# A change to a kernel

A Trainium2 kernel in Tile for eight cores. Each change is traced through the code before it is run; then its result is given, and at the end why.

## The inputs

From the reference program:

~~~python
D_MODEL = 1024
BATCH = 1
SEQ = 256
DEPTH = 1
ATTN_HEADS = 8
ATTN_WIDTH = D_MODEL // 2
ATTN_HEAD_DIM = ATTN_WIDTH // ATTN_HEADS
MLSTM_HEADS = 4
MLSTM_WIDTH = D_MODEL - ATTN_WIDTH
MLSTM_HEAD_DIM = MLSTM_WIDTH // MLSTM_HEADS
IN_COLS = 3 * ATTN_WIDTH + 2 * MLSTM_WIDTH
CONV_WIDTH = 4
MLSTM_CHUNK = 64
MOBA_BLOCK = 256
MOBA_TOPK = 3
MOBA_QCHUNK = 32
D_FF = ((8 * D_MODEL // 3 + 127) // 128) * 128
N_MOD = 9
EPS = 1e-6
kernel_name = 'hymba_moba_mlstm_macaron_adaln'
_first_inputs = setup_float32
_narrow_inputs = setup_float32
~~~

The reference program's inputs, by name, type and shape, before any split over the cores:

~~~text
x: bfloat16 [1, 256, 1024]
c: bfloat16 [1, 1024]
w_ada: bfloat16 [1, 1024, 9216]
b_ada: bfloat16 [1, 9216]
ffn1_norm: bfloat16 [1, 1024]
ffn1_w_gate: bfloat16 [1, 1024, 2816]
ffn1_w_up: bfloat16 [1, 1024, 2816]
ffn1_w_down: bfloat16 [1, 2816, 1024]
mix_norm: bfloat16 [1, 1024]
w_in: bfloat16 [1, 1024, 2560]
conv_w: bfloat16 [1, 4, 512]
conv_b: bfloat16 [1, 512]
w_q_m: bfloat16 [1, 4, 128, 128]
w_k_m: bfloat16 [1, 4, 128, 128]
w_v_m: bfloat16 [1, 4, 128, 128]
w_if: bfloat16 [1, 1536, 8]
b_if: bfloat16 [1, 8]
mlstm_norm: bfloat16 [1, 512]
mlstm_skip: bfloat16 [1, 512]
attn_norm: bfloat16 [1, 512]
w_out: bfloat16 [1, 1024, 1024]
ffn2_norm: bfloat16 [1, 1024]
ffn2_w_gate: bfloat16 [1, 1024, 2816]
ffn2_w_up: bfloat16 [1, 1024, 2816]
ffn2_w_down: bfloat16 [1, 2816, 1024]
final_norm: bfloat16 [1024]
~~~

## The kernel

This version passes the check below.

~~~python
import math
from concourse import bass, mybir
BF = mybir.dt.bfloat16
FH = mybir.dt.float16
F32 = mybir.dt.float32
I32 = mybir.dt.int32
AF = mybir.ActivationFunctionType
ALU = mybir.AluOpType
AX = mybir.AxisListType
ET = mybir.EngineType
ALL = ("core_a", "core_b", "hbm")
HEAD = ("core_a", "core_b")
EPS = 1e-6
PIECES = ((0, 4), (4, 6), (6, 8))
def input_shard_spec():
    return {
        "x": (None, ALL, None),
        "c": (None, ALL),
        "w_ada": (None, ALL, None),
        "ffn1_w_gate": (None, None, ALL),
        "ffn1_w_up": (None, None, ALL),
        "ffn1_w_down": (None, ALL, None),
        "ffn2_w_gate": (None, None, ALL),
        "ffn2_w_up": (None, None, ALL),
        "ffn2_w_down": (None, ALL, None),
        "conv_w": (None, None, HEAD),
        "conv_b": (None, HEAD),
        "w_q_m": (None, HEAD, None, None),
        "w_k_m": (None, HEAD, None, None),
        "w_v_m": (None, HEAD, None, None),
        "w_if": (None, HEAD, None),
        "mlstm_norm": (None, HEAD),
        "mlstm_skip": (None, HEAD),
    }
def kernel(tc, ins, outs):
    nc = tc.nc
    G = [list(range(8))]
    V, S, PE, GP, SP = nc.vector, nc.scalar, nc.tensor, nc.gpsimd, nc.sync
    def after(dma, ev):
        tc.add_manual_dep(dma.ins, ev.ins.name, mybir.DependencyInfo(mybir.DependencyClass.Sync, mybir.DependencyReason.DATA), reason="load order")
    with (
        tc.sbuf_pool(name="sb", bufs=1) as sb,
        tc.psum_pool(name="pa", bufs=8) as pa,
    ):
        def ps(name):
            return pa.tile([128, 512], F32, name=name, tag="a")
        def pst(name, dt=BF):
            return pa.tile([128, 1024], dt, name=name, tag="a")
        def T(name, shape, dt=F32):
            return sb.tile(list(shape), dt, name=name)
        ag1 = T("ag1", [128, 8, 16])
        ag2 = T("ag2", [128, 8, 8])
        ag3 = T("ag3", [128, 8, 16])
        ag4 = T("ag4", [128, 8, 32])
        h1a = [T(f"h1{h}", [128, 8, 128], FH) for h in "ab"]
        r1 = [T(f"r1{i}", [128, 8, 32 * (b - a)], BF) for i, (a, b) in enumerate(PIECES)]
        h2a = [T(f"h2{h}", [128, 8, 128], FH) for h in "ab"]
        gr = T("gr", [128, 8, 4])
        mixar = T("mixar", [128, 4, 32], BF)
        mixmr = T("mixmr", [128, 8, 32], BF)
        h3a = [T(f"h3{h}", [128, 8, 128], BF) for h in "ab"]
        r2 = [T(f"r2{i}", [128, 8, 32 * (b - a)], BF) for i, (a, b) in enumerate(PIECES)]
        yall = [T(f"yall{h}", [32, 8, 256], BF) for h in "abcd"]
        shared = [ag1, ag2, ag3, ag4, *h1a, *r1, *h2a, gr, mixar, mixmr, *h3a, *r2, *yall]
        ct = T("ct", [128, 1], BF)
        ada = T("ada", [128, 9216], BF)
        rows = T("rows", [80, 128], BF)
        wg1, wu1, wg2, wu2 = (T(n, [128, 8, 352], BF) for n in ("wg1", "wu1", "wg2", "wu2"))
        wd1, wd2 = (T(n, [128, 3, 1024], BF) for n in ("wd1", "wd2"))
        win = T("win", [128, 8, 448], BF)
        woa = T("woa", [128, 4, 1024], BF)
        wom = T("wom", [128, 4, 1024], BF)
        xown = T("xown", [32, 1024], BF)
        wqkv = T("wqkv", [128, 3, 128], BF)
        rows2 = T("rows2", [31, 128], BF)
        an = T("an", [128, 4], BF)
        wif = T("wif", [128, 3, 8], BF)
        bif = T("bif", [1, 8], BF)
        with (
            tc.collective(replica_groups=G, shared_outs=[t[:] for t in shared], sems=len(shared)) as cc,
            tc.manual_schedule(engines={ET.PE, ET.Activation, ET.DVE, ET.Pool, ET.SP}),
        ):
            sems = dict(zip([id(t) for t in shared], cc.sems))
            def exchange(dst, src, repeat=None, rearrange=None, sizes=None):
                kw = dict(repeat=repeat) if repeat else dict(rearrange=rearrange)
                s = sems[id(dst)]
                n = cc.remote_dma_broadcast_einops(dst[:], src, remote_sem=s, sizes=sizes, **kw)
                cc.wait_inc(s, n, acquire=[dst[:]])
            def allgather(dst, src):
                exchange(dst, src, repeat="R p f -> S p R f")
            def alltoall(dst, src):
                exchange(dst, src, rearrange="R p S f -> S p R f")
            wa = ins["w_ada"][0]
            def ld(dst, src, ev=None, eng=SP):
                d = eng.dma_start(out=dst, in_=src)
                if ev is not None:
                    after(d, ev)
                return d
            def kp(src):
                return src.rearrange("(k p) f -> p k f", p=128)
            def ld_ada(c0, c1, ev=None):
                ld(ada[:, c0 * 128:c1 * 128], wa[:, c0 * 128:c1 * 128], ev)
            def ld_down(dst, src, ev=None):
                ld(dst[:, 0:2, :], kp(src[0][0:256, :]), ev)
                ld(dst[0:96, 2, :], src[0][256:352, :], ev)
            S.preload_act_table_set("natural_log_exp_and_others")
            ld_ada(0, 16)
            ld(ct[:], ins["c"][0].rearrange("(p o) -> p o", o=1), eng=S)
            ld(xown[:], ins["x"][0])
            ld(rows[0:72, :], ins["b_ada"][0].rearrange("(r f) -> r f", f=128), eng=S)
            ld(rows[72:80, :], ins["ffn1_norm"][0].rearrange("(r f) -> r f", f=128), eng=S)
            wgs, wus = kp(ins["ffn1_w_gate"][0]), kp(ins["ffn1_w_up"][0])
            ld(wg1[:, 0:4], wgs[:, 0:4])
            ld(wif[:], ins["w_if"][0].rearrange("(w p) g -> p w g", p=128))
            ld(wu1[:, 0:2], wus[:, 0:2])
            ident = T("ident", [128, 128], BF)
            identh = T("identh", [128, 128], FH)
            identf = T("identf", [128, 128])
            onesb = T("onesb", [128, 128], BF)
            onesf = T("onesf", [128, 256])
            tri = T("tri", [128, 256])
            ntri = T("ntri", [128, 256])
            mask = T("mask", [128, 256], BF)
            maskT = T("maskT", [128, 384], BF)
            xm = T("xm", [128, 260], FH)
            nonesb = T("nonesb", [1, 128], BF)
            trib = T("trib", [128, 256], BF)
            ntrib = T("ntrib", [128, 256], BF)
            vm = T("vm", [128, 2, 129], BF)
            zrow = T("zrow", [1, 256])
            epst = T("epst", [128, 1])
            lneps = T("lneps", [128, 1])
            dummy = T("dummy", [128, 256], BF)
            V.memset(dummy[:], 0.0)
            GP.memset(ident[:], 0.0)
            GP.affine_select(ident[:], ident[:], pattern=[[1, 128]], compare_op=ALU.not_equal, fill=1.0, base=0, channel_multiplier=-1)
            V.memset(epst[:], EPS)
            V.memset(lneps[:], math.log(EPS))
            V.memset(onesb[:], 1.0)
            V.memset(onesf[:], 1.0)
            V.memset(mask[:], 0.0)
            V.memset(maskT[:], 0.0)
            V.memset(xm[:, 0:4], 0.0)
            V.memset(vm[:, :, 128:129], 1.0)
            V.memset(zrow[:], 0.0)
            V.memset(nonesb[:], -1.0)
            V.memset(ntri[:], -1.0)
            GP.affine_select(tri[:], onesf[:], pattern=[[1, 256]], compare_op=ALU.is_ge, fill=0.0, base=0, channel_multiplier=-1)
            GP.affine_select(ntri[:], ntri[:], pattern=[[1, 256]], compare_op=ALU.is_ge, fill=0.0, base=0, channel_multiplier=-1)
            GP.affine_select(mask[:, 128:256], mask[:, 128:256], pattern=[[-1, 128]], compare_op=ALU.is_ge, fill=-1e30, base=0, channel_multiplier=1)
            GP.affine_select(maskT[:, 0:128], maskT[:, 0:128], pattern=[[1, 128]], compare_op=ALU.is_ge, fill=-1e30, base=0, channel_multiplier=-1)
            GP.affine_select(maskT[:, 256:384], maskT[:, 256:384], pattern=[[1, 128]], compare_op=ALU.is_ge, fill=-1e30, base=0, channel_multiplier=-1)
            V.tensor_copy(identh[:], ident[:])
            V.tensor_copy(identf[:], ident[:])
            V.tensor_copy(trib[:], tri[:])
            V.tensor_copy(ntrib[:], ntri[:])
            def warm(n):
                p = ps("warm")
                for _ in range(n):
                    PE.matmul(p[:, 0:256], lhsT=dummy[:, 0:128], rhs=dummy[:], start=True, stop=True)
            def rsqrt(nm, src, scale, shape):
                x, y = T(nm + "x", shape), T(nm + "y", shape)
                S.activation(x[:], src, AF.Ln, scale=scale, bias=epst[0:shape[0], :])
                S.activation(y[:], x[:], AF.Exp, scale=-0.5)
                return y
            mods = T("mods", [128, 72])
            cons = T("cons", [128, 80])
            def ada_mm(c0, c1, nm, copy):
                p = ps(nm + "p")
                n = c1 - c0
                for j in range(n):
                    PE.matmul(p[:, j:j + 1], lhsT=ada[:, (c0 + j) * 128:(c0 + j + 1) * 128], rhs=ct[:], start=True, stop=True)
                snd = T(nm + "s", [128, n])
                return copy(snd[:], p[:, 0:n]), snd
            def ada_piece(c0, c1, dst, nm, copy):
                e, snd = ada_mm(c0, c1, nm, copy)
                allgather(dst, snd[:])
                return e
            def ada_sum(c0, c1, src, nm):
                t = T(nm + "t", [128, c1 - c0])
                V.tensor_reduce(t[:], src[:].rearrange("p r c -> p c r"), axis=AX.X, op=ALU.add)
                V.tensor_tensor(mods[:, c0:c1], t[:], cons[:, c0:c1], ALU.add)
            def norm_scale(nm, sc_col, norm):
                t = T(nm, [128, 8])
                V.scalar_tensor_tensor(t[:], in0=mods[:, sc_col:sc_col + 8], scalar=1.0, in1=norm, op0=ALU.add, op1=ALU.mult)
                return t
            ss = T("ss", [32, 2])
            junk = T("junk", [32, 1024], BF)
            warm(12)
            S.activation(junk[:, 0:384], xown[:, 0:384], AF.Square, accum_out=ss[:, 0:1])
            V.scalar_tensor_tensor(junk[:, 384:1024], in0=xown[:, 384:1024], scalar=1.0, in1=xown[:, 384:1024], op0=ALU.mult, op1=ALU.mult, accum_out=ss[:, 1:2])
            ev1, ad1s = ada_mm(0, 16, "ad1", S.copy)
            allgather(ag1, ad1s[:])
            ld(wg1[:, 4:8], wgs[:, 4:8], ev1)
            for j, n in enumerate(("w_q_m", "w_k_m", "w_v_m")):
                ld(wqkv[:, j, :], ins[n][0, 0])
            ld(wu1[:, 2:4], wus[:, 2:4])
            V.tensor_tensor(ss[:, 0:1], ss[:, 0:1], ss[:, 1:2], ALU.add)
            rst = rsqrt("n1", ss[:, 0:1], 1.0 / 1024, [32, 1])
            S.preload_act_table_set("silu_and_others")
            warm(4)
            tpc = pst("consT")
            PE.transpose(tpc[:, 0:80], rows[:], ident[0:80, 0:80])
            V.tensor_copy(cons[:], tpc[:, 0:80])
            dg1 = T("dg1", [32, 32], FH)
            V.tensor_scalar(dg1[:], identh[0:32, 0:32], rst[:, 0:1], None, op0=ALU.mult)
            warm(4)
            xT = [ps("xTa"), ps("xTb")]
            for k in range(8):
                PE.matmul(xT[(k // 2) % 2][:, k * 32:(k + 1) * 32], lhsT=xown[:, k * 128:(k + 1) * 128], rhs=dg1[:], start=True, stop=True)
            warm(9)
            ada_sum(0, 16, ag1, "ad1")
            A1 = norm_scale("A1", 8, cons[:, 72:80])
            for h in range(2):
                o = T(f"n1h{h}", [128, 128], FH)
                for k in range(4 * h, 4 * h + 4):
                    src = xT[(k // 2) % 2][:, k * 32:(k + 1) * 32]
                    dst = o[:, (k % 4) * 32:(k % 4) * 32 + 32]
                    if k % 4 < 2:
                        V.tensor_scalar(dst, src, A1[:, k:k + 1], mods[:, k:k + 1], op0=ALU.mult, op1=ALU.add)
                    else:
                        evh = S.activation(dst, src, AF.Identity, scale=A1[:, k:k + 1], bias=mods[:, k:k + 1])
                allgather(h1a[h], o[:])
            ld(wu1[:, 4:8], wus[:, 4:8], evh)
            ld_ada(16, 24, evh)
            ld_down(wd1, ins["ffn1_w_down"], evh)
            def chunk(t, k):
                return t[k // 4][:, :, (k % 4) * 32:(k % 4) * 32 + 32]
            FT = ((0, 128), (128, 128), (256, 96))
            def ffn(nm, rhs, wg, wu, wd, gcol, recv, mid=None, post=None):
                act = T(nm + "act", [128, 3, 256], BF)
                sg = T(nm + "sg", [128, 3, 256])
                hg = T(nm + "hg", [128, 8])
                pg = [ps(nm + "pg") for _ in FT]
                for i, (f0, fs) in enumerate(FT):
                    for k in range(4):
                        PE.matmul(pg[i][0:fs, 0:256], lhsT=wg[:, k, f0:f0 + fs], rhs=rhs(k), start=k == 0, stop=False)
                for i, (f0, fs) in enumerate(FT):
                    for k in range(4, 8):
                        PE.matmul(pg[i][0:fs, 0:256], lhsT=wg[:, k, f0:f0 + fs], rhs=rhs(k), start=False, stop=k == 7)
                    S.activation(sg[0:fs, i, :], pg[i][0:fs, 0:256], AF.Silu)
                S.preload_act_table_set("natural_log_exp_and_others")
                for i, (f0, fs) in enumerate(FT):
                    pu = ps(nm + "pu")
                    for k in range(8):
                        PE.matmul(pu[0:fs, 0:256], lhsT=wu[:, k, f0:f0 + fs], rhs=rhs(k), start=k == 0, stop=k == 7)
                    V.tensor_tensor(act[0:fs, i, :], sg[0:fs, i, :], pu[0:fs, 0:256], ALU.mult)
                    if i == 0 and mid:
                        mid()
                    if i == 1:
                        if post:
                            post()
                        V.tensor_scalar(hg[:], mods[:, gcol:gcol + 8], 1.0, 0.5, op0=ALU.add, op1=ALU.mult)
                part = [T(f"{nm}part{i}", [128, 8, 32 * (b - a)], BF) for i, (a, b) in enumerate(PIECES)]
                pd = {}
                def down(d, i):
                    f0, fs = FT[i]
                    if d not in pd:
                        pd[d] = ps(nm + "pd")
                    PE.matmul(pd[d][:, 0:256], lhsT=wd[0:fs, i, d * 128:(d + 1) * 128], rhs=act[0:fs, i, :], start=i == 0, stop=i == 2)
                for i in range(2):
                    for d in range(3):
                        down(d, i)
                for d in range(3):
                    down(d, 2)
                for q, (a, b) in enumerate(PIECES):
                    for d in range(a, b):
                        if d >= 3:
                            for i in range(3):
                                down(d, i)
                        o = part[q][:, :, (d - a) * 32:(d - a) * 32 + 32]
                        pv = pd[d][:, 0:256].rearrange("p (s t) -> p s t", s=8)
                        if d % 2:
                            e = V.tensor_scalar(o, pv, hg[:, d:d + 1], None, op0=ALU.mult)
                        else:
                            e = S.activation(o, pv, AF.Copy, scale=hg[:, d:d + 1])
                    alltoall(recv[q], part[q][:])
                return e
            def recv_sum(p, recv):
                for r in range(8):
                    PE.matmul(p, lhsT=ident[:], rhs=recv[:, r, :], start=False, stop=r == 7, skip_group_check=True)
            def b3(ap, n=4):
                return ap.unsqueeze(2).to_broadcast([128, n, 32])
            def r3(t):
                return t[:].unsqueeze(1).to_broadcast([128, 4, 32])
            def k3(ap):
                return ap.rearrange("p (k t) -> p k t", t=32)
            class Norm:
                def __init__(self, nm):
                    self.nm = nm
                    self.sq = T(nm + "sq", [128, 256], BF)
                    self.u = [T(f"{nm}u{h}", [128, 128]) for h in "ab"]
                    self.p = ps(nm + "ss")
                def square(self, src, a, b):
                    S.activation(self.sq[:, a * 32:b * 32], src, AF.Square)
                def sum(self, a, b):
                    for k in range(a, b):
                        PE.matmul(self.p[:, 0:32], lhsT=onesb[:], rhs=self.sq[:, k * 32:(k + 1) * 32], start=k == 0, stop=k == 7)
                def scale(self, src, A, a, b):
                    c = (a % 4) * 32
                    V.tensor_tensor(k3(self.u[a // 4][:, c:c + 32 * (b - a)]), k3(src), b3(A[:, a:b], b - a), ALU.mult)
                def finish(self):
                    self.r = rsqrt(self.nm, self.p[:, 0:32], 1.0 / 1024, [128, 32])
            def norm_send(n, dst, dt, sh=None):
                n.finish()
                S.preload_act_table_set("silu_and_others")
                for h in range(2):
                    o = T(f"{n.nm}h{h}", [128, 128], dt)
                    e = V.tensor_tensor(k3(o[:] if sh is None else n.u[h][:]), k3(n.u[h][:]), r3(n.r), ALU.mult)
                    if sh is not None:
                        e = V.tensor_tensor(k3(o[:]), k3(n.u[h][:]), b3(mods[:, sh + 4 * h:sh + 4 * h + 4]), ALU.add)
                    allgather(dst[h], o[:])
                return e
            vec = T("vec", [128, 31])
            diag = T("diag", [128, 4, 128], BF)
            wT = T("wT", [128, 3, 128], BF)
            wif16 = T("wif16", [128, 3, 16], BF)
            b16 = T("b16", [1, 16], BF)
            wgate = T("wgate", [128, 32], BF)
            bgate = T("bgate", [128, 16])
            w16 = wif16[:].rearrange("p w (h d g) -> p w h d g", h=4, d=2)
            wv8 = wif[:].rearrange("p w (g h) -> p w h g", g=2)
            bi16 = b16[:].rearrange("p (h d g) -> p h d g", h=4, d=2)
            bi8 = bif[:].rearrange("p (g h) -> p h g", g=2)
            pid = SP.partition_id()
            wi = kp(ins["w_in"][0])
            def ld_win(c0, n, off, ev=None):
                ld(win[:, :, c0:c0 + n], wi[:, :, bass.ds(off, n)], ev)
            ld(bif[:], ins["b_if"][0:1, :], evh, eng=GP)
            ld(rows2[0:4, :], ins["conv_w"][0], eng=GP)
            ld(rows2[4:5, :], ins["conv_b"][0:1, :], eng=GP)
            ld(rows2[5:6, :], ins["mlstm_skip"][0:1, :], eng=GP)
            ld(rows2[6:7, :], ins["mlstm_norm"][0:1, :], eng=GP)
            for i, n in enumerate(("mix_norm", "ffn2_norm")):
                ld(rows2[7 + 8 * i:15 + 8 * i, :], ins[n][0].rearrange("(r f) -> r f", f=128), eng=GP)
            ld(rows2[23:31, :], ins["final_norm"].rearrange("(r f) -> r f", f=128), eng=GP)
            ld(an[:], ins["attn_norm"][0].rearrange("(q c) -> q c", c=4), eng=GP)
            def f1_mid():
                ev = ada_piece(16, 24, ag2, "ad2", V.tensor_copy)
                ld_ada(24, 40, ev)
                ld_win(0, 128, 1536 + (pid // 2) * 128)
                ld_win(128, 64, pid * 64)
            def f1_post():
                ada_sum(16, 24, ag2, "ad2")
            ev2 = ffn("f1", lambda k: chunk(h1a, k), wg1, wu1, wd1, 16, r1, mid=f1_mid, post=f1_post)
            ld_win(192, 64, 1024 + pid * 64, ev2)
            ld_win(320, 128, 2048 + (pid // 2) * 128, ev2)
            ada_piece(24, 40, ag3, "ad3", V.tensor_copy)
            tp, tp2 = pst("prep"), pst("prep2")
            PE.transpose(tp2[:, 0:31], rows2[:], ident[0:31, 0:31])
            V.tensor_copy(vec[:], tp2[:, 0:31])
            for d in range(2):
                for w in range(3):
                    V.tensor_copy(w16[:, w, :, d, :], wv8[:, w])
                V.tensor_scalar(bi16[:, :, d, :], bi8, 0.25, None, op0=ALU.mult)
            ada_sum(24, 40, ag3, "ad3")
            A2 = norm_scale("A2", 32, vec[:, 7:15])
            sh2, bsh = T("sh2", [128, 8], FH), T("bsh", [128, 3])
            V.tensor_copy(sh2[:], mods[:, 24:32])
            x1 = T("x1", [128, 256])
            x1p = [ps(f"f1pr{q}")[:, 0:32 * (b - a)] for q, (a, b) in enumerate(PIECES)]
            n2 = Norm("n2")
            for q, (a, b) in enumerate(PIECES):
                for k in range(a, b):
                    PE.matmul(x1p[q][:, (k - a) * 32:(k - a) * 32 + 32], lhsT=xown[:, k * 128:(k + 1) * 128], rhs=ident[0:32, 0:32], start=k == a, stop=False, skip_group_check=True)
            for q, (a, b) in enumerate(PIECES):
                recv_sum(x1p[q], r1[q])
                n2.square(x1p[q], a, b)
                n2.scale(x1p[q], A2, a, b)
                if q == 1:
                    for j in range(3):
                        PE.transpose(tp[:, j * 128:(j + 1) * 128], wqkv[:, j, :], ident[:])
                    S.copy(wT[:].rearrange("p a b -> p (a b)"), tp[:, 0:384])
                if q:
                    n2.sum(*PIECES[q - 1])
            n2.sum(*PIECES[-1])
            ev3 = norm_send(n2, h2a, FH)
            ld_win(256, 64, 512 + pid * 64, ev3)
            ld(woa[:], ins["w_out"][0][0:512, :].rearrange("(q c) f -> q c f", c=4), ev3)
            pw = ps("pwc")
            def shift_bias(j, c0):
                for k in range(8):
                    PE.matmul(pw[:, 48 + j:49 + j], lhsT=win[:, k, c0:c0 + 128], rhs=sh2[:, k:k + 1], start=k == 0, stop=k == 7)
            PE.matmul(pw[:, 0:16], lhsT=wT[:, 0, :], rhs=wif16[:, 0, :], start=True, stop=False)
            PE.matmul(pw[:, 0:16], lhsT=wT[:, 1, :], rhs=wif16[:, 1, :], start=False, stop=True)
            PE.matmul(pw[:, 16:32], lhsT=wT[:, 2, :], rhs=wif16[:, 2, :], start=True, stop=True)
            PE.matmul(pw[:, 32:48], lhsT=onesb[0:1, :], rhs=b16[:], start=True, stop=True)
            shift_bias(0, 0)
            warm(9)
            shift_bias(1, 128)
            warm(6)
            S.copy(wgate[:], pw[:, 0:32])
            S.copy(bsh[:, 0:2], pw[:, 48:50])
            S.copy(bgate[:], pw[:, 32:48])
            for q, (a, b) in enumerate(PIECES):
                S.copy(x1[:, a * 32:b * 32], x1p[q])
            for j in range(4):
                V.tensor_scalar(diag[:, j, :], ident[:], vec[:, j:j + 1], None, op0=ALU.mult)
            def proj(p, c0, n, ks=range(8)):
                for k in ks:
                    PE.matmul(p[0:n, 0:256], lhsT=win[:, k, c0:c0 + n], rhs=chunk(h2a, k), start=k == 0, stop=k == 7)
            p_x, p_z, p_c, p_g, p_qv = (ps(n) for n in ("p_x", "p_z", "p_c", "p_g", "p_qv"))
            proj(p_x, 0, 128, range(0, 4))
            proj(p_z, 320, 128, range(0, 2))
            proj(p_x, 0, 128, range(4, 8))
            shift_bias(2, 320)
            S.copy(bsh[:, 2:3], pw[:, 50:51])
            V.tensor_scalar(xm[:, 4:260], p_x[:, 0:256], bsh[:, 0:1], None, op0=ALU.add)
            proj(p_z, 320, 128, range(2, 6))
            proj(p_qv, 128, 128, range(0, 3))
            for j in range(4):
                PE.matmul(p_c[:, 0:256], lhsT=diag[:, j, :], rhs=xm[:, 1 + j:257 + j], start=j == 0, stop=j == 3)
            proj(p_z, 320, 128, range(6, 8))
            xc = T("xc", [128, 256], BF)
            S.activation(xc[:], p_c[:, 0:256], AF.Silu, bias=vec[:, 4:5])
            zs = T("zs", [128, 256])
            S.activation(zs[:], p_z[:, 0:256], AF.Silu, bias=bsh[:, 2:3])
            S.preload_act_table_set("natural_log_exp_and_others")
            for t in range(2):
                PE.matmul(p_g[:, t * 16:(t + 1) * 16], lhsT=xm[:, 4 + t * 128:132 + t * 128], rhs=wgate[:, 16:32], start=t == 0, stop=False, skip_group_check=True)
            proj(p_qv, 128, 128, range(3, 7))
            for t in range(2):
                PE.matmul(p_g[:, t * 16:(t + 1) * 16], lhsT=xc[:, t * 128:(t + 1) * 128], rhs=wgate[:, 0:16], start=False, stop=t == 1, skip_group_check=True)
            gs = T("gs", [128, 8, 4])
            ev4 = V.tensor_tensor(gs[:].rearrange("p s (t g) -> p t s g", t=2), p_g[:, 0:32].rearrange("p (t s g) -> p t s g", t=2, s=8), bgate[:].rearrange("p (s g) -> p s g", g=2).unsqueeze(1).to_broadcast([128, 2, 8, 2]), ALU.add)
            alltoall(gr, gs[:])
            ld_ada(40, 72, ev4)
            ld(wom[:], kp(ins["w_out"][0][512:1024, :]), ev4)
            proj(p_qv, 128, 128, range(7, 8))
            qv = T("qv", [128, 256], BF)
            V.tensor_scalar(qv[:], p_qv[:, 0:256], bsh[:, 1:2], None, op0=ALU.add)
            p_k, p_m, p_vm, p_W = ps("p_k"), ps("p_m"), ps("p_vm"), ps("p_W")
            proj(p_k, 256, 64)
            kT = T("kT", [64, 256], BF)
            PE.matmul(p_m[:, 0:256], lhsT=wqkv[:, 0, :], rhs=xc[:], start=True, stop=True)
            PE.matmul(p_m[:, 256:512], lhsT=wqkv[:, 1, :], rhs=xc[:], start=True, stop=True)
            for t in range(2):
                PE.matmul(p_vm[:, t * 128:(t + 1) * 128], lhsT=xm[:, 4 + t * 128:132 + t * 128], rhs=wqkv[:, 2, :], start=True, stop=True)
            PE.matmul(p_W[:, 0:384], lhsT=ident[:], rhs=maskT[:], start=True, stop=False, skip_group_check=True)
            zn, zsn = T("zn", [128, 256], BF), T("zsn", [128, 256], BF)
            GP.tensor_scalar(zsn[:], zs[:], vec[:, 6:7], None, op0=ALU.mult)
            GP.tensor_scalar(zn[:], xc[:], vec[:, 5:6], None, op0=ALU.mult)
            GP.tensor_tensor(zn[:], zn[:], zs[:], ALU.mult)
            g4 = T("g4", [128, 2, 2])
            ab, el, acol = (T(n, [128, 2]) for n in ("ab", "el", "acol"))
            mnh, mnl, elh, ell, ih = (T(n, [128, 2], FH) for n in ("mnh", "mnl", "elh", "ell", "ih"))
            V.tensor_reduce(g4[:].rearrange("p a b -> p (a b)"), gr[:].rearrange("p (r d) f -> p d f r", d=2)[:, 0], axis=AX.X, op=ALU.add)
            fcol, icol = g4[:, :, 1], g4[:, :, 0]
            S.activation(ab[:], fcol, AF.Abs)
            S.activation(ab[:], ab[:], AF.Exp, scale=-1.0)
            S.activation(elh[:], ab[:], AF.Ln, bias=1.0)
            S.activation(el[:], ab[:], AF.Ln, bias=1.0)
            V.tensor_scalar(mnh[:], fcol, 0.0, None, op0=ALU.min)
            V.tensor_copy(ih[:], icol)
            V.tensor_copy(kT[:], p_k[0:64, 0:256])
            V.scalar_tensor_tensor(mnl[:], in0=fcol, scalar=0.0, in1=mnh[:], op0=ALU.min, op1=ALU.subtract)
            qm, km = T("qm", [128, 256], BF), T("km", [128, 256], BF)
            S.activation(km[:], p_m[:, 256:512], AF.Copy, scale=128.0 ** -0.5)
            S.copy(qm[:], p_m[:, 0:256])
            V.tensor_copy(vm[:, :, 0:128], p_vm[:, 0:256].rearrange("p (a b) -> p a b", a=2))
            tz = pst("zsT")
            zsT = T("zsT", [128, 2, 128], BF)
            p_r, p_F = ps("p_r"), ps("p_F")
            p_s = [ps("p_s0"), ps("p_s1")]
            def row(lhsT, rhs, start, stop):
                PE.matmul(p_r[0:1, 0:256], lhsT=lhsT[:, 0:1], rhs=rhs[:, 0:256], start=start, stop=False, skip_group_check=True)
                PE.matmul(p_r[0:1, 128:256], lhsT=lhsT[:, 1:2], rhs=rhs[:, 0:128], start=False, stop=stop, skip_group_check=True)
            def col(m, rhs, start, stop):
                PE.matmul(p_F[:, 0:2], lhsT=m[:, 0:128], rhs=rhs[:], start=start, stop=False, skip_group_check=True)
                PE.matmul(p_F[:, 1:2], lhsT=m[:, 128:256], rhs=rhs[:, 0:1], start=False, stop=stop, skip_group_check=True)
            def score(t):
                n = 128 * (t + 1)
                PE.matmul(p_s[t][:, 0:n], lhsT=ident[:], rhs=mask[:, 256 - n:256], start=True, stop=False)
                PE.matmul(p_s[t][:, 0:n], lhsT=qv[0:64, t * 128:(t + 1) * 128], rhs=kT[:, 0:n], start=False, stop=True)
            mx, rsum = T("mx", [128, 2]), T("rsum", [128, 2])
            prob = T("prob", [128, 2, 256], BF)
            def row_max(t):
                V.tensor_reduce(mx[:, t:t + 1], p_s[t][:, 0:128 * (t + 1)], axis=AX.X, op=ALU.max)
                V.tensor_scalar(mx[:, t:t + 1], mx[:, t:t + 1], -0.125, None, op0=ALU.mult)
            def softmax_exp(t):
                n = 128 * (t + 1)
                S.activation(prob[:, t, 0:n], p_s[t][:, 0:n], AF.Exp, scale=0.125, bias=mx[:, t:t + 1], accum_out=rsum[:, t:t + 1])
            dgr = T("dgr", [128, 2, 128], FH)
            def softmax_scale(t, eng):
                V.reciprocal(rsum[:, t:t + 1], rsum[:, t:t + 1])
                eng.tensor_scalar(dgr[:, t, :], identh[:], rsum[:, t:t + 1], None, op0=ALU.mult)
            row(mnh, ntrib, True, False)
            for t in range(2):
                PE.matmul(p_r[0:1, t * 128:t * 128 + 128], lhsT=ih[:, t:t + 1], rhs=ident[:], start=False, stop=False, skip_group_check=True)
            row(elh, trib, False, True)
            score(0)
            V.tensor_tensor(ell[:], el[:], elh[:], ALU.subtract)
            col(trib, mnh, True, False)
            col(trib, mnl, False, False)
            col(ntrib, elh, False, False)
            col(ntrib, ell, False, True)
            score(1)
            mrow = T("mrow", [1, 256], BF)
            V.tensor_tensor_scan(mrow[:], p_r[0:1, 0:256], zrow[:], 0.0, ALU.max, ALU.max)
            V.tensor_tensor(acol[:], icol, p_F[:, 0:2], ALU.subtract)
            row_max(0)
            row_max(1)
            tv = pst("vT")
            p_ms = ps("p_ms")
            PE.matmul(p_W[:, 0:256], lhsT=nonesb[:], rhs=mrow[:], start=False, stop=False, skip_group_check=True)
            PE.matmul(p_W[:, 256:384], lhsT=nonesb[:], rhs=mrow[:, 128:256], start=False, stop=True, skip_group_check=True)
            for t in range(2):
                PE.matmul(p_F[:, t:t + 1], lhsT=mrow[:, t * 128:t * 128 + 128], rhs=onesb[0:1, 0:1], start=False, stop=True, skip_group_check=True)
            PE.matmul(p_ms[:, 0:256], lhsT=km[:, 0:128], rhs=qm[:], start=True, stop=True)
            PE.matmul(p_ms[:, 256:384], lhsT=km[:, 128:256], rhs=qm[:, 128:256], start=True, stop=True)
            for t in range(2):
                PE.transpose(tv[:, t * 64:(t + 1) * 64], qv[64:128, t * 128:(t + 1) * 128], ident[64:128, 64:128])
            for t in range(2):
                PE.transpose(tz[:, t * 128:(t + 1) * 128], zsn[:, t * 128:(t + 1) * 128], ident[:])
            v = T("v", [128, 2, 64], BF)
            W, em2 = T("W", [128, 384]), T("em2", [128, 2])
            S.activation(W[:, 0:256], p_W[:, 0:256], AF.Exp, bias=acol[:, 0:1])
            softmax_exp(0)
            S.activation(W[:, 256:384], p_W[:, 256:384], AF.Exp, bias=acol[:, 1:2])
            softmax_exp(1)
            S.activation(em2[:], p_F[:, 0:2], AF.Exp, scale=-2.0, bias=lneps[:])
            sT = T("sT", [128, 384], BF)
            V.tensor_tensor(sT[:, 0:256], p_ms[:, 0:256], W[:, 0:256], ALU.mult)
            V.tensor_copy(zsT[:].rearrange("p a b -> p (a b)"), tz[:, 0:256])
            softmax_scale(0, GP)
            V.tensor_tensor(sT[:, 256:384], p_ms[:, 256:384], W[:, 256:384], ALU.mult)
            p_n = [ps("p_n0"), ps("p_n1")]
            PE.matmul(p_n[0][:, 0:129], lhsT=sT[:, 0:128], rhs=vm[:, 0, :], start=True, stop=True)
            PE.matmul(p_n[1][:, 0:129], lhsT=sT[:, 128:256], rhs=vm[:, 0, :], start=True, stop=False)
            PE.matmul(p_n[1][:, 0:129], lhsT=sT[:, 256:384], rhs=vm[:, 1, :], start=False, stop=True)
            p_ad = ps("ad4p")
            st6, mv, d2, dsq = T("st6", [128, 2, 6]), T("mv", [128, 2, 2]), T("d2", [128, 2]), T("dsq", [128, 2])
            def ad4(a, b):
                for j in range(a, b):
                    PE.matmul(p_ad[:, j:j + 1], lhsT=ada[:, (40 + j) * 128:(41 + j) * 128], rhs=ct[:], start=True, stop=True)
            ad4(0, 20)
            V.bn_stats(st6[:, 0, :], p_n[0][:, 0:128])
            V.tensor_copy(v[:].rearrange("p a b -> p (a b)"), tv[:, 0:128])
            softmax_scale(1, V)
            tpp = ps("probT")
            PE.matmul(tpp[:, 0:128], lhsT=prob[:, 0, 0:128], rhs=dgr[:, 0, :], start=True, stop=True)
            PE.matmul(tpp[:, 128:256], lhsT=prob[:, 1, 0:128], rhs=dgr[:, 1, :], start=True, stop=True)
            PE.matmul(tpp[:, 256:384], lhsT=prob[:, 1, 128:256], rhs=dgr[:, 1, :], start=True, stop=True)
            ad4(20, 32)
            for t in range(2):
                S.activation(dsq[:, t:t + 1], p_n[t][:, 128:129], AF.Square, scale=EPS ** 0.5)
            V.bn_stats(st6[:, 1, :], p_n[1][:, 0:128])
            for t in range(2):
                V.bn_aggr(mv[:, t, :], st6[:, t, :])
            for t in range(2):
                V.scalar_tensor_tensor(d2[:, t:t + 1], in0=dsq[:, t:t + 1], scalar=em2[:, t:t + 1], in1=mv[:, t, 1:2], op0=ALU.max, op1=ALU.add)
            prT = T("prT", [128, 384], BF)
            S.copy(prT[:], tpp[:, 0:384])
            ad4s = T("ad4s", [128, 32])
            S.copy(ad4s[:], p_ad[:, 0:32])
            allgather(ag4, ad4s[:])
            lnl, rl = T("lnl", [128, 2]), T("rl", [128, 2])
            S.activation(lnl[:], d2[:], AF.Ln)
            S.activation(rl[:], lnl[:], AF.Exp, scale=-0.5)
            nz = T("nz", [128, 2, 128])
            for t in range(2):
                V.scalar_tensor_tensor(nz[:, t, :], in0=p_n[t][:, 0:128], scalar=mv[:, t, 0:1], in1=zsT[:, t, :], op0=ALU.subtract, op1=ALU.mult)
            p_o = ps("p_o")
            PE.matmul(p_o[0:64, 0:256], lhsT=v[:, 0, :], rhs=prT[:, 0:256], start=True, stop=False)
            PE.matmul(p_o[0:64, 128:256], lhsT=v[:, 1, :], rhs=prT[:, 256:384], start=False, stop=True)
            hn = T("hn", [128, 2, 128], BF)
            mixa, mixm = T("mixa", [64, 256], BF), T("mixm", [128, 256], BF)
            S.copy(mixa[:], p_o[0:64, 0:256])
            exchange(mixar, mixa[:].rearrange("p (s t) -> p s t", s=8), rearrange="R (p c) S f -> S (R p) c f", sizes=dict(c=4))
            tpn = [ps("hnT0"), ps("hnT1")]
            for t in range(2):
                PE.matmul(tpn[t][:, 0:128], lhsT=ident[:], rhs=zn[:, t * 128:t * 128 + 128], start=True, stop=False)
            for t in range(2):
                V.tensor_scalar(hn[:, t, :], nz[:, t, :], rl[:, t:t + 1], None, op0=ALU.mult)
            for t in range(2):
                PE.matmul(tpn[t][:, 0:128], lhsT=hn[:, t, :], rhs=ident[:], start=False, stop=True)
            V.tensor_copy(mixm[:, 0:128], tpn[0][:, 0:128])
            ev5 = S.copy(mixm[:, 128:256], tpn[1][:, 0:128])
            alltoall(mixmr, mixm[:].rearrange("p (s t) -> p s t", s=8))
            ld(wg2[:], kp(ins["ffn2_w_gate"][0]), ev5)
            ld(wu2[:], kp(ins["ffn2_w_up"][0]), ev5)
            oan = T("oan", [128, 4, 32], BF)
            sqa = T("sqa", [128, 128], BF)
            V.tensor_tensor(oan[:], mixar[:], an[:].unsqueeze(2).to_broadcast([128, 4, 32]), ALU.mult)
            S.activation(k3(sqa[:]), mixar[:], AF.Square)
            ada_sum(40, 72, ag4, "ad4")
            g2p = T("g2p", [128, 8])
            V.tensor_scalar(g2p[:], mods[:, 40:48], 1.0, None, op0=ALU.add)
            A3 = norm_scale("A3", 56, vec[:, 15:23])
            p_a = ps("p_a")
            p_wa = [ps("p_wa0"), ps("p_wa1")]
            p_wm = [ps("p_wm0"), ps("p_wm1")]
            pre, x2 = T("pre", [128, 256]), T("x2", [128, 256])
            sl = [slice(0, 128), slice(128, 256)]
            def w_att(h):
                for d in range(4 * h, 4 * h + 4):
                    o = (d % 4) * 32
                    for c in range(4):
                        PE.matmul(p_wa[h][:, o:o + 32], lhsT=woa[:, c, d * 128:(d + 1) * 128], rhs=oan[:, c, :], start=c == 0, stop=c == 3)
            def w_mem(h):
                for d in range(4 * h, 4 * h + 4):
                    o = (d % 4) * 32
                    for r in range(4):
                        PE.matmul(p_wm[h][:, o:o + 32], lhsT=wom[:, r, d * 128:(d + 1) * 128], rhs=mixmr[:, 2 * r, :], start=r == 0, stop=r == 3)
            for c in range(4):
                PE.matmul(p_a[:, 0:32], lhsT=onesb[:], rhs=sqa[:, c * 32:(c + 1) * 32], start=c == 0, stop=c == 3)
            w_att(0)
            w_att(1)
            ra = rsqrt("na", p_a[:, 0:32], 1.0 / 512, [128, 32])
            for h in range(2):
                V.tensor_tensor(k3(pre[:, sl[h]]), k3(p_wa[h][:, 0:128]), r3(ra), ALU.mult)
            w_mem(0)
            w_mem(1)
            n3 = Norm("n3")
            for h in range(2):
                V.tensor_tensor(pre[:, sl[h]], p_wm[h][:, 0:128], pre[:, sl[h]], ALU.add)
            for h in range(2):
                V.tensor_tensor(k3(pre[:, sl[h]]), k3(pre[:, sl[h]]), b3(g2p[:, h * 4:h * 4 + 4]), ALU.mult)
            for h in range(2):
                V.tensor_tensor(x2[:, sl[h]], pre[:, sl[h]], x1[:, sl[h]], ALU.add)
                n3.square(x2[:, sl[h]], 4 * h, 4 * h + 4)
            warm(3)
            n3.sum(0, 4)
            warm(2)
            n3.sum(4, 8)
            for h in range(2):
                n3.scale(x2[:, sl[h]], A3, 4 * h, 4 * h + 4)
            ev7 = norm_send(n3, h3a, BF, 48)
            warm(11)
            ld_down(wd2, ins["ffn2_w_down"], ev7)
            ffn("f2", lambda k: chunk(h3a, k), wg2, wu2, wd2, 64, r2)
            sq = T("sq", [128, 256], BF)
            u = T("u", [128, 256], BF)
            p_t = ps("p_t")
            tp = [pst("yTa"), pst("yTb")]
            def fin_sum(a, b):
                for k in range(a, b):
                    PE.matmul(p_t[0:32, 0:1], lhsT=sq[:, k * 32:(k + 1) * 32], rhs=onesb[:, 0:1], start=k == 0, stop=k == 7)
            def fin_tr(a, b):
                for k in range(a, b):
                    PE.transpose(tp[k // 4][0:32, (k % 4) * 128:(k % 4) * 128 + 128], u[:, k * 32:(k + 1) * 32], ident[:])
            pf = [ps(f"f2p{q}") for q in range(len(PIECES))]
            for q, (a, b) in enumerate(PIECES):
                PE.matmul(pf[q][:, 0:32 * (b - a)], lhsT=identf[:], rhs=x2[:, a * 32:b * 32], start=True, stop=False, skip_group_check=True)
            for q, (a, b) in enumerate(PIECES):
                w = 32 * (b - a)
                sl = slice(a * 32, b * 32)
                p = pf[q]
                recv_sum(p[:, 0:w], r2[q])
                S.activation(sq[:, sl], p[:, 0:w], AF.Square)
                V.tensor_tensor(k3(u[:, sl]), k3(p[:, 0:w]), b3(vec[:, 23 + a:23 + b], b - a), ALU.mult)
                if q:
                    fin_sum(*PIECES[q - 1])
            fin_tr(*PIECES[0])
            fin_sum(*PIECES[-1])
            fin_tr(*PIECES[1])
            fin_tr(*PIECES[2])
            rf = rsqrt("nf", p_t[0:32, 0:1], 1.0 / 1024, [32, 1])
            yt = [T(f"yt{h}", [32, 256], BF) for h in range(4)]
            for h in (0, 2, 1, 3):
                src = tp[h // 2][0:32, (h % 2) * 256:(h % 2) * 256 + 256]
                if h < 2:
                    V.tensor_scalar(yt[h][:], src, rf[:, 0:1], None, op0=ALU.mult)
                else:
                    S.activation(yt[h][:], src, AF.Copy, scale=rf[:, 0:1])
                allgather(yall[h], yt[h][:])
            for h in (0, 2, 1, 3):
                SP.dma_start(out=outs[0][0][:, h * 256:(h + 1) * 256].rearrange("(r p) f -> p r f", p=32), in_=yall[h][:])
~~~

## The check

Each version is built for the chip and then run in the instruction-level simulator with its race detector on. The run must end, and the outputs must be finite and agree with the reference within bounds. A version can fail by a data race, a semaphore race, a deadlock, NaN or inf, wrong values, a read of memory that it has not written, or a refusal by the build. The simulator fills memory that was never written with NaN and refuses most reads of bytes that still belong to an earlier tile. Tile gives a tile its slot at its first write; tiles of one tag take their slots in the order in which the code first writes them, while other ready work may be reordered; a deadlock over slots is found when the kernel is built. The race detector takes semaphore waits and drains, with what follows from them, as order. Queue order serves between TensorE's matmuls and transposes, except in the row-tile case below; on another engine it does not order a compute instruction's write after an earlier compute instruction's read, whatever the distance. It also counts as data races, when nothing orders them, two engines on one PSUM bank and 32-partition quadrant, reads included; two matmuls from different row tiles of one tiling mode into one bank and quadrant; and two Pool instructions in which different Q7 cores both read or both write the same 16 partitions, the cores being counted from each operand's start partition. A wait on an engine's compute instruction covers its earlier compute instructions. Most reads of SBUF or PSUM bytes last written under another tensor's name are refused, padding included.

## Change 1, to the kernel above

~~~diff
--- before.py
+++ after.py
@@ -197,7 +197,6 @@
             ld(wu1[:, 2:4], wus[:, 2:4])
             V.tensor_tensor(ss[:, 0:1], ss[:, 0:1], ss[:, 1:2], ALU.add)
             rst = rsqrt("n1", ss[:, 0:1], 1.0 / 1024, [32, 1])
-            S.preload_act_table_set("silu_and_others")
             warm(4)
             tpc = pst("consT")
             PE.transpose(tpc[:, 0:80], rows[:], ident[0:80, 0:80])
@@ -221,6 +220,7 @@
                     else:
                         evh = S.activation(dst, src, AF.Identity, scale=A1[:, k:k + 1], bias=mods[:, k:k + 1])
                 allgather(h1a[h], o[:])
+            S.preload_act_table_set("silu_and_others")
             ld(wu1[:, 4:8], wus[:, 4:8], evh)
             ld_ada(16, 24, evh)
             ld_down(wd1, ins["ffn1_w_down"], evh)
@@ -335,11 +335,11 @@
                 ld(rows2[7 + 8 * i:15 + 8 * i, :], ins[n][0].rearrange("(r f) -> r f", f=128), eng=GP)
             ld(rows2[23:31, :], ins["final_norm"].rearrange("(r f) -> r f", f=128), eng=GP)
             ld(an[:], ins["attn_norm"][0].rearrange("(q c) -> q c", c=4), eng=GP)
+            ld_win(128, 64, pid * 64)
             def f1_mid():
                 ev = ada_piece(16, 24, ag2, "ad2", V.tensor_copy)
                 ld_ada(24, 40, ev)
                 ld_win(0, 128, 1536 + (pid // 2) * 128)
-                ld_win(128, 64, pid * 64)
             def f1_post():
                 ada_sum(16, 24, ag2, "ad2")
             ev2 = ffn("f1", lambda k: chunk(h1a, k), wg1, wu1, wd1, 16, r1, mid=f1_mid, post=f1_post)
@@ -388,7 +388,7 @@
             shift_bias(0, 0)
             warm(9)
             shift_bias(1, 128)
-            warm(6)
+            warm(5)
             S.copy(wgate[:], pw[:, 0:32])
             S.copy(bsh[:, 0:2], pw[:, 48:50])
             S.copy(bgate[:], pw[:, 32:48])
@@ -407,7 +407,7 @@
             S.copy(bsh[:, 2:3], pw[:, 50:51])
             V.tensor_scalar(xm[:, 4:260], p_x[:, 0:256], bsh[:, 0:1], None, op0=ALU.add)
             proj(p_z, 320, 128, range(2, 6))
-            proj(p_qv, 128, 128, range(0, 3))
+            proj(p_qv, 128, 128, range(0, 2))
             for j in range(4):
                 PE.matmul(p_c[:, 0:256], lhsT=diag[:, j, :], rhs=xm[:, 1 + j:257 + j], start=j == 0, stop=j == 3)
             proj(p_z, 320, 128, range(6, 8))
@@ -418,7 +418,7 @@
             S.preload_act_table_set("natural_log_exp_and_others")
             for t in range(2):
                 PE.matmul(p_g[:, t * 16:(t + 1) * 16], lhsT=xm[:, 4 + t * 128:132 + t * 128], rhs=wgate[:, 16:32], start=t == 0, stop=False, skip_group_check=True)
-            proj(p_qv, 128, 128, range(3, 7))
+            proj(p_qv, 128, 128, range(2, 6))
             for t in range(2):
                 PE.matmul(p_g[:, t * 16:(t + 1) * 16], lhsT=xc[:, t * 128:(t + 1) * 128], rhs=wgate[:, 0:16], start=False, stop=t == 1, skip_group_check=True)
             gs = T("gs", [128, 8, 4])
@@ -426,7 +426,7 @@
             alltoall(gr, gs[:])
             ld_ada(40, 72, ev4)
             ld(wom[:], kp(ins["w_out"][0][512:1024, :]), ev4)
-            proj(p_qv, 128, 128, range(7, 8))
+            proj(p_qv, 128, 128, range(6, 8))
             qv = T("qv", [128, 256], BF)
             V.tensor_scalar(qv[:], p_qv[:, 0:256], bsh[:, 1:2], None, op0=ALU.add)
             p_k, p_m, p_vm, p_W = ps("p_k"), ps("p_m"), ps("p_vm"), ps("p_W")
@@ -434,9 +434,6 @@
             kT = T("kT", [64, 256], BF)
             PE.matmul(p_m[:, 0:256], lhsT=wqkv[:, 0, :], rhs=xc[:], start=True, stop=True)
             PE.matmul(p_m[:, 256:512], lhsT=wqkv[:, 1, :], rhs=xc[:], start=True, stop=True)
-            for t in range(2):
-                PE.matmul(p_vm[:, t * 128:(t + 1) * 128], lhsT=xm[:, 4 + t * 128:132 + t * 128], rhs=wqkv[:, 2, :], start=True, stop=True)
-            PE.matmul(p_W[:, 0:384], lhsT=ident[:], rhs=maskT[:], start=True, stop=False, skip_group_check=True)
             zn, zsn = T("zn", [128, 256], BF), T("zsn", [128, 256], BF)
             GP.tensor_scalar(zsn[:], zs[:], vec[:, 6:7], None, op0=ALU.mult)
             GP.tensor_scalar(zn[:], xc[:], vec[:, 5:6], None, op0=ALU.mult)
@@ -457,7 +454,6 @@
             qm, km = T("qm", [128, 256], BF), T("km", [128, 256], BF)
             S.activation(km[:], p_m[:, 256:512], AF.Copy, scale=128.0 ** -0.5)
             S.copy(qm[:], p_m[:, 0:256])
-            V.tensor_copy(vm[:, :, 0:128], p_vm[:, 0:256].rearrange("p (a b) -> p a b", a=2))
             tz = pst("zsT")
             zsT = T("zsT", [128, 2, 128], BF)
             p_r, p_F = ps("p_r"), ps("p_F")
@@ -481,33 +477,33 @@
                 n = 128 * (t + 1)
                 S.activation(prob[:, t, 0:n], p_s[t][:, 0:n], AF.Exp, scale=0.125, bias=mx[:, t:t + 1], accum_out=rsum[:, t:t + 1])
             dgr = T("dgr", [128, 2, 128], FH)
-            def softmax_scale(t, eng):
-                V.reciprocal(rsum[:, t:t + 1], rsum[:, t:t + 1])
-                eng.tensor_scalar(dgr[:, t, :], identh[:], rsum[:, t:t + 1], None, op0=ALU.mult)
             row(mnh, ntrib, True, False)
             for t in range(2):
                 PE.matmul(p_r[0:1, t * 128:t * 128 + 128], lhsT=ih[:, t:t + 1], rhs=ident[:], start=False, stop=False, skip_group_check=True)
             row(elh, trib, False, True)
+            for t in range(2):
+                PE.matmul(p_vm[:, t * 128:(t + 1) * 128], lhsT=xm[:, 4 + t * 128:132 + t * 128], rhs=wqkv[:, 2, :], start=True, stop=True)
+            PE.matmul(p_W[:, 0:384], lhsT=ident[:], rhs=maskT[:], start=True, stop=False, skip_group_check=True)
             score(0)
             V.tensor_tensor(ell[:], el[:], elh[:], ALU.subtract)
             col(trib, mnh, True, False)
             col(trib, mnl, False, False)
             col(ntrib, elh, False, False)
             col(ntrib, ell, False, True)
-            score(1)
             mrow = T("mrow", [1, 256], BF)
             V.tensor_tensor_scan(mrow[:], p_r[0:1, 0:256], zrow[:], 0.0, ALU.max, ALU.max)
             V.tensor_tensor(acol[:], icol, p_F[:, 0:2], ALU.subtract)
             row_max(0)
-            row_max(1)
+            V.tensor_copy(vm[:, :, 0:128], p_vm[:, 0:256].rearrange("p (a b) -> p a b", a=2))
             tv = pst("vT")
             p_ms = ps("p_ms")
             PE.matmul(p_W[:, 0:256], lhsT=nonesb[:], rhs=mrow[:], start=False, stop=False, skip_group_check=True)
             PE.matmul(p_W[:, 256:384], lhsT=nonesb[:], rhs=mrow[:, 128:256], start=False, stop=True, skip_group_check=True)
-            for t in range(2):
-                PE.matmul(p_F[:, t:t + 1], lhsT=mrow[:, t * 128:t * 128 + 128], rhs=onesb[0:1, 0:1], start=False, stop=True, skip_group_check=True)
             PE.matmul(p_ms[:, 0:256], lhsT=km[:, 0:128], rhs=qm[:], start=True, stop=True)
             PE.matmul(p_ms[:, 256:384], lhsT=km[:, 128:256], rhs=qm[:, 128:256], start=True, stop=True)
+            score(1)
+            for t in range(2):
+                PE.matmul(p_F[:, t:t + 1], lhsT=mrow[:, t * 128:t * 128 + 128], rhs=onesb[0:1, 0:1], start=False, stop=True, skip_group_check=True)
             for t in range(2):
                 PE.transpose(tv[:, t * 64:(t + 1) * 64], qv[64:128, t * 128:(t + 1) * 128], ident[64:128, 64:128])
             for t in range(2):
@@ -515,14 +511,16 @@
             v = T("v", [128, 2, 64], BF)
             W, em2 = T("W", [128, 384]), T("em2", [128, 2])
             S.activation(W[:, 0:256], p_W[:, 0:256], AF.Exp, bias=acol[:, 0:1])
+            S.activation(W[:, 256:384], p_W[:, 256:384], AF.Exp, bias=acol[:, 1:2])
             softmax_exp(0)
-            S.activation(W[:, 256:384], p_W[:, 256:384], AF.Exp, bias=acol[:, 1:2])
             softmax_exp(1)
             S.activation(em2[:], p_F[:, 0:2], AF.Exp, scale=-2.0, bias=lneps[:])
             sT = T("sT", [128, 384], BF)
             V.tensor_tensor(sT[:, 0:256], p_ms[:, 0:256], W[:, 0:256], ALU.mult)
+            row_max(1)
             V.tensor_copy(zsT[:].rearrange("p a b -> p (a b)"), tz[:, 0:256])
-            softmax_scale(0, GP)
+            V.reciprocal(rsum[:, 0:1], rsum[:, 0:1])
+            GP.tensor_scalar(dgr[:, 0, :], identh[:], rsum[:, 0:1], None, op0=ALU.mult)
             V.tensor_tensor(sT[:, 256:384], p_ms[:, 256:384], W[:, 256:384], ALU.mult)
             p_n = [ps("p_n0"), ps("p_n1")]
             PE.matmul(p_n[0][:, 0:129], lhsT=sT[:, 0:128], rhs=vm[:, 0, :], start=True, stop=True)
@@ -536,7 +534,9 @@
             ad4(0, 20)
             V.bn_stats(st6[:, 0, :], p_n[0][:, 0:128])
             V.tensor_copy(v[:].rearrange("p a b -> p (a b)"), tv[:, 0:128])
-            softmax_scale(1, V)
+            V.reciprocal(rsum[:, 1:2], rsum[:, 1:2])
+            V.bn_stats(st6[:, 1, :], p_n[1][:, 0:128])
+            V.tensor_scalar(dgr[:, 1, :], identh[:], rsum[:, 1:2], None, op0=ALU.mult)
             tpp = ps("probT")
             PE.matmul(tpp[:, 0:128], lhsT=prob[:, 0, 0:128], rhs=dgr[:, 0, :], start=True, stop=True)
             PE.matmul(tpp[:, 128:256], lhsT=prob[:, 1, 0:128], rhs=dgr[:, 1, :], start=True, stop=True)
@@ -544,7 +544,6 @@
             ad4(20, 32)
             for t in range(2):
                 S.activation(dsq[:, t:t + 1], p_n[t][:, 128:129], AF.Square, scale=EPS ** 0.5)
-            V.bn_stats(st6[:, 1, :], p_n[1][:, 0:128])
             for t in range(2):
                 V.bn_aggr(mv[:, t, :], st6[:, t, :])
             for t in range(2):
@@ -612,21 +611,26 @@
             w_mem(0)
             w_mem(1)
             n3 = Norm("n3")
-            for h in range(2):
+            def x2_sum(h):
                 V.tensor_tensor(pre[:, sl[h]], p_wm[h][:, 0:128], pre[:, sl[h]], ALU.add)
-            for h in range(2):
+            def x2_gate(h):
                 V.tensor_tensor(k3(pre[:, sl[h]]), k3(pre[:, sl[h]]), b3(g2p[:, h * 4:h * 4 + 4]), ALU.mult)
-            for h in range(2):
+            def x2_res(h):
                 V.tensor_tensor(x2[:, sl[h]], pre[:, sl[h]], x1[:, sl[h]], ALU.add)
                 n3.square(x2[:, sl[h]], 4 * h, 4 * h + 4)
-            warm(3)
+            x2_sum(0)
+            x2_gate(0)
+            x2_sum(1)
+            x2_res(0)
+            x2_gate(1)
+            n3.scale(x2[:, sl[0]], A3, 0, 4)
+            x2_res(1)
+            n3.scale(x2[:, sl[1]], A3, 4, 8)
+            warm(6)
             n3.sum(0, 4)
-            warm(2)
             n3.sum(4, 8)
-            for h in range(2):
-                n3.scale(x2[:, sl[h]], A3, 4 * h, 4 * h + 4)
             ev7 = norm_send(n3, h3a, BF, 48)
-            warm(11)
+            warm(12)
             ld_down(wd2, ins["ffn2_w_down"], ev7)
             ffn("f2", lambda k: chunk(h3a, k), wg2, wu2, wd2, 64, r2)
             sq = T("sq", [128, 256], BF)
~~~

### Trace

1. Hunks, in order.
 - The `silu_and_others` preload moves behind the `h1a` loop.
 - `ld_win(128, 64, pid * 64)` moves ahead of `ffn("f1")`.
 - `warm(6)` becomes 5.
 - The `p_qv` ranges become 0-2, 2-6 and 6-8.
 - The `p_vm` and `p_W` first matmuls move behind `row(elh, ...)`, and the `vm` copy moves behind `row_max(0)`.
 - `score(1)` moves behind `p_ms`; the `p_F` mrow matmuls follow it.
 - The second `W` exp goes before `softmax_exp(0)`.
 - `row_max(1)` goes behind the first `sT` product.
 - `softmax_scale` is written inline, and `bn_stats` of `p_n[1]` comes earlier.
 - The x2 chain is interleaved, `n3.scale` comes earlier, and the warm counts change to 6 and 12.

2. Table preload. Does anything on ScalarE between the old and new place need silu? Only `AF.Identity` runs there. The Trainium skill says that cheap functions such as relu, copy and identity are filler in every set. The first `AF.Silu` is in `ffn`, behind the new place. Nothing is lost.

3. `ld_win(128, 64, ...)`. Columns 128:192 of `win` have no earlier writer or reader; the first reader is `shift_bias(1, 128)`. `pid` and `wi` are defined above the new line. The load needs no event, since it overwrites nothing.

4. `p_qv`. The trips are k = 0,1, then 2,3,4,5, then 6,7. `start=k == 0` and `stop=k == 7` are each met once, and all eight k are covered. The matmuls interleaved with them write `p_c`, `p_z` and `p_g`, which are other banks, so no `start` clears the bits of `p_qv`. The group closes before `qv` reads it.

5. PSUM slots, tag "a", eight banks. The new first-write order from `p_k` is p_k, p_m, p_r, p_vm, p_W, p_s0, p_F, p_ms, p_s1, tv, tz, p_n0, p_n1, p_ad, tpp. Could this cycle?
 - Before `p_r` and its followers, the older tiles `pw`, `p_x`, `p_z`, `p_c`, `p_g`, `p_qv` have readers already issued.
 - `p_k` and `p_m` go free with `kT`, `km` and `qm`. `p_r` goes free with the scan.
 - At `tz` the live tiles are p_vm, p_W, p_s0, p_F, p_ms, p_s1, tv and tz, at most eight.
 - `p_n0` can take the bank of `p_vm`, whose `vm` copy is on VectorE before the `sT` product, or that of `p_W`, freed by the two `W` exps.
 - `p_n1` takes another of these. `p_ad` and `tpp` follow `p_s0`, `p_F`, `p_ms` and `p_s1`, whose last readers need none of the new tiles.
 No cycle appears.

6. `p_vm` and `p_W` contents. The `p_vm` matmuls read `xm` and `wqkv`, written long before. The `vm` copy is written after them and before `p_n`. The mask matmul on `p_W` has `start=True` and still precedes the `nonesb` matmuls with `start=False`, so the accumulation is kept.

7. `p_F`. The `col` calls still precede `acol`, and the mrow matmuls still follow `acol` in the code, as `acol` needs. `score(1)` between them writes `p_s[1]`, a separate bank.

8. `row_max(1)`: does the maximum still reach the exponential? The kernel's ScalarE order is now
 `S.activation(W[:, 0:256], ...)`, `S.activation(W[:, 256:384], ...)`, `softmax_exp(0)`, `softmax_exp(1)`, `S.activation(em2[:], ...)`.
 Only after these does the code trace `V.tensor_tensor(sT[:, 0:256], ...)` and then `row_max(1)`.
 With t=1, `softmax_exp` has n=256 and issues `AF.Exp, scale=0.125, bias=mx[:, 1:2], accum_out=rsum[:, 1:2]`.
 The writers of `mx` traced before it are those of `row_max(0)`, which write `mx[:, 0:1]` only: the reduce into column 0 and the multiply by -0.125 on column 0.

9. Could another line have written `mx[:, 1:2]`? `mx, rsum = T("mx", [128, 2]), T("rsum", [128, 2])` only allocates. `sb` has `bufs=1` and each tile has its own name, so no earlier generation of `mx` filled the column. No memset names `mx`. The removed `row_max(1)` line, behind `row_max(0)`, was the only earlier writer.

10. Could scheduling repair the order? Dependencies follow the traced accesses: `softmax_exp(1)` reads first, and `row_max(1)` writes later, so the edge between them makes the write wait for the read. ScalarE is also under `manual_schedule`, so its order is the written one. The read therefore takes column 1 with no producer, on every schedule and on every core. The bank `p_s[1]` is read by both engines, but the same edge through `mx` keeps those two reads apart, so this is not a race or a hang.

11. Consequence. The bias is 128 partitions of unwritten SBUF, which the simulator holds as NaN. `Exp` of NaN is NaN in `prob[:, 1, :]` and in `rsum[:, 1:2]`. From there it would go through `dgr`, `tpp`, `prT`, `mixa` and the exchange. The late `row_max(1)` fills `mx[:, 1:2]`, but nothing reads it afterwards.

12. Remaining places.
 - GpSimd's scale of `dgr[:, 0, :]` reads `identh` and `rsum` in SBUF, after the reciprocal. This is legal.
 - `bn_stats(st6[:, 1, :], p_n[1])` comes after the `p_n[1]` matmuls and before `bn_aggr`.
 - In the x2 chain each half runs sum, gate, residual, then `n3.scale` on the finished `x2`, with `A3` formed above. Half 0 never reads half 1.
 - `n3.sum(0, 4)` and `n3.sum(4, 8)` follow both squares, and `warm(6)` uses its own tile.

13. Weighing. Slots, accumulation groups, table sets and the x2 interleaving hold. One fault is certain: `softmax_exp(1)` uses `mx[:, 1:2]` before its only writer. It is met first as a read of never-written memory; the NaN that follows is the same fault seen one instruction later, and is the nearest alternative. The forecast is a failure by an unwritten read.

Verdict before the run: it reads memory that it has not written, or goes out of bounds (chance of passing: 3 in 100).

### Result

The version read memory that it had not written, or went out of bounds.

~~~text
concourse.bass_interp.WorkerFailure: Worker process crashed during simulation: 2 (exit code 1), 3 (exit code 1), 4 (exit code 1), 5 (exit code 1), 6 (exit code 1), 7 (exit code 1), 8 (exit code 1)
Worker 2 raised RuntimeError: Attempt to read data for sbuf tensor mx_735 (id: 124) accessed memory that's uninitialized
(The other workers' errors are in this exception's `raised`, and on stderr.)
~~~

## Trying a fix

Step 8 found this fault: the unwritten tensor `mx_735` is the tile `mx`, whose column 1 `softmax_exp(1)` takes as bias ahead of `row_max(1)`. The repair must trace the row maximum first; moving it with the first `sT` product keeps the order the change chose on both engines.

~~~diff
--- before.py
+++ after.py
@@ -514,9 +514,9 @@
             S.activation(W[:, 256:384], p_W[:, 256:384], AF.Exp, bias=acol[:, 1:2])
             softmax_exp(0)
-            softmax_exp(1)
-            S.activation(em2[:], p_F[:, 0:2], AF.Exp, scale=-2.0, bias=lneps[:])
             sT = T("sT", [128, 384], BF)
             V.tensor_tensor(sT[:, 0:256], p_ms[:, 0:256], W[:, 0:256], ALU.mult)
             row_max(1)
+            softmax_exp(1)
+            S.activation(em2[:], p_F[:, 0:2], AF.Exp, scale=-2.0, bias=lneps[:])
             V.tensor_copy(zsT[:].rearrange("p a b -> p (a b)"), tz[:, 0:256])
             V.reciprocal(rsum[:, 0:1], rsum[:, 0:1])
~~~

`softmax_exp(1)` now waits for the multiply that finishes `mx[:, 1:2]`. That chain needs only `score(1)`, `p_ms` and the first `W` exponential, all traced earlier, so no cycle between the engines arises. The order of first writes to the eight PSUM banks is unchanged. What remains is a fault elsewhere in the change that the early stop hid; a pass is likely. Chance of passing: 92 in 100.

The patched version passed the check.

The pass confirms the cure: the exponential now has its bias written first, and each engine keeps the change's order. The forecast's "needs only" is too narrow, since on VectorE the chain also stands behind the scan, `acol`, `row_max(0)` and the `vm` copy, all traced earlier. `softmax_exp(1)` gives up its overlap with the first `sT` product. The other hunks passed together, none alone; the patched version was not run on a chip.

## Why change 1 failed

The deciding rule is in the check: a version can fail by a read of memory that it has not written, and here the read of `mx[:, 1:2]` as bias is refused. A write of the same bytes that is traced later can only be held behind that read. In the passing kernel `row_max(1)` stood directly behind `row_max(0)`, ahead of both exponentials. A chip (not run) would use whatever bytes lie in the column; the division by `rsum` cancels a moderate bias, but a large or NaN one overflows, empties or poisons the rows.

The trace in hindsight. The forecast was right. Step 8 decided it, by setting `softmax_exp(1)` against the later `row_max(1)`; step 9 excluded any other writer, and the printed code bears that out. The message lists workers 2 to 8; the softmax lines are the same on every core, as step 10 has it. Step 10 also leans on a reading of `manual_schedule`, whose behaviour is not printed. Step 11's NaN path was not run, because the read itself was refused first. A deadlock over slots is found when the kernel is built, and the failing version already reached the simulator, so step 5's finding of no cycle is borne out. The first result said nothing of what comes behind the refused read, the hunks of step 12 among it; the patched version keeps those hunks and passes, as a whole.

To carry over. When a call that writes a tile is moved, check for each index that a write of the bytes still stands ahead of every call that reads them, here the row maximum ahead of the exponential that takes its column as bias.
